# A change to a kernel

A Trainium2 kernel in raw Bass. Each change is traced through the code before it is run; then its result is given, and at the end why.

## The inputs

From the reference program:

~~~python
D_MODEL = 1024
BATCH = 1
SEQ = 1024
DEPTH = 1
DEC_BATCH = 8
DEC_SEQ = 8
PAST_LEN = 1024
PAGE_SIZE = 128
HEAD_DIM = 64
HEADS_PER_GROUP = 4
WINDOWS = (128, 512, 2048)
DILATIONS = (1, 4, 16)
N_GROUPS = len(WINDOWS)
N_ATTN_HEADS = N_GROUPS * HEADS_PER_GROUP
ATTN_WIDTH = N_ATTN_HEADS * HEAD_DIM
ATTN_OUT = HEADS_PER_GROUP * HEAD_DIM
ATTN_SCALE = HEAD_DIM ** -0.5
ROPE_THETA = 10000.0
CONV_WIDTH = 768
CONV_K = 3
IN_SPLITS = (ATTN_WIDTH, 2 * ATTN_WIDTH, 3 * ATTN_WIDTH,
             3 * ATTN_WIDTH + CONV_WIDTH, 3 * ATTN_WIDTH + 2 * CONV_WIDTH,
             3 * ATTN_WIDTH + 3 * CONV_WIDTH, 3 * ATTN_WIDTH + 3 * CONV_WIDTH + D_MODEL)
IN_WIDTH = 3 * ATTN_WIDTH + 3 * CONV_WIDTH + 2 * D_MODEL
N_KEYS = 128
N_EXPERTS = N_KEYS * N_KEYS
PEER_HEADS = 8
PEER_TOPK = 16
PEER_KEY_DIM = 256
PEER_BLOCK = 128
NORM_EPS = 1e-6
kernel_name = 'hybrid_dilated_swa_shortconv_peer_step'
_drawn_inputs = setup_inputs
def setup_inputs(seed: int = 0) -> dict:
    key = jax.random.key(seed)
    ks = iter(jax.random.split(key, 32))
    def nrm(shape, scale):
        return jax.random.normal(next(ks), shape, jnp.float32) * scale
    cache_len = [min(w, PAST_LEN) for w in WINDOWS]
    return {
        'x_prompt': nrm((BATCH, SEQ, D_MODEL), 1.0),
        'x_sample': nrm((DEC_BATCH, DEC_SEQ, D_MODEL), 1.0),
        'cache_kv0': nrm((DEPTH, DEC_BATCH, cache_len[0], 2, HEADS_PER_GROUP, HEAD_DIM), 1.0),
        'cache_kv1': nrm((DEPTH, DEC_BATCH, cache_len[1], 2, HEADS_PER_GROUP, HEAD_DIM), 1.0),
        'cache_kv2': nrm((DEPTH, DEC_BATCH, cache_len[2], 2, HEADS_PER_GROUP, HEAD_DIM), 1.0),
        'state_conv': nrm((DEPTH, DEC_BATCH, CONV_K - 1, CONV_WIDTH), 1.0),
        'c_prompt': nrm((BATCH, D_MODEL), 1.0),
        'c_sample': nrm((DEC_BATCH, D_MODEL), 1.0),
        'norm1_g': 1.0 + nrm((DEPTH, D_MODEL), 0.1),
        'norm2_g': 1.0 + nrm((DEPTH, D_MODEL), 0.1),
        'norm_f_g': 1.0 + nrm((D_MODEL,), 0.1),
        'w_ada': nrm((DEPTH, D_MODEL, 6 * D_MODEL), 0.5 * D_MODEL ** -0.5),
        'b_ada': nrm((DEPTH, 6 * D_MODEL), 0.02),
        'w_in': nrm((DEPTH, D_MODEL, IN_WIDTH), D_MODEL ** -0.5),
        'conv_w': nrm((DEPTH, CONV_K, CONV_WIDTH), CONV_K ** -0.5),
        'w_attn_o': nrm((DEPTH, ATTN_OUT, D_MODEL), ATTN_OUT ** -0.5),
        'w_conv_o': nrm((DEPTH, CONV_WIDTH, D_MODEL), CONV_WIDTH ** -0.5),
        'w_o': nrm((DEPTH, D_MODEL, D_MODEL), D_MODEL ** -0.5),
        'w_query': nrm((DEPTH, D_MODEL, PEER_HEADS * PEER_KEY_DIM), D_MODEL ** -0.5),
        'sub_keys': nrm((DEPTH, 2, N_KEYS, PEER_KEY_DIM // 2), (PEER_KEY_DIM // 2) ** -0.5),
        'expert_u': nrm((DEPTH, N_EXPERTS, D_MODEL), D_MODEL ** -0.5),
        'expert_v': nrm((DEPTH, N_EXPERTS, D_MODEL), PEER_HEADS ** -0.5),
    }
def setup_inputs(seed=0):
    import zlib
    import numpy as np
    out = dict(_drawn_inputs(seed))
    spreads = {}
    factors = {'cache_kv0': 4.717, 'cache_kv1': 4.689, 'cache_kv2': 6.475, 'norm2_g': 2.784}
    for name, (base, spread) in spreads.items():
        noise = np.random.default_rng([zlib.crc32(name.encode()), seed]).standard_normal(out[name].shape)
        drawn = base * np.exp(spread * noise) if base else spread * noise
        out[name] = __import__('jax').numpy.asarray(drawn.astype(out[name].dtype))
    for name, factor in factors.items():
        out[name] = (out[name] * factor).astype(out[name].dtype)
    return out
~~~

## The kernel

This version passes the check below. Parts that the changes do not touch are left out, as marked.

~~~python
from contextlib import ExitStack
import concourse.bass as bass
import numpy as np
from concourse import mybir
F32 = mybir.dt.float32
BF16 = mybir.dt.bfloat16
U32 = mybir.dt.uint32
ALU = mybir.AluOpType
ACT = mybir.ActivationFunctionType
AX = mybir.AxisListType.X
P = 128
D = 1024
DC = D // P
SEQ = 1024
NSEQ = 8
NEW = 8
NS = NSEQ * NEW
TOK = SEQ + NS
PT = SEQ // P
NT = PT + 1
PAST = 1024
HD = 64
# ... lines 23 to 28 left out
CW = 768
# ... lines 30 to 33 left out
C_Q, C_K, C_V, C_B = 0, AW, 2 * AW, 3 * AW
C_GA = 3 * AW + 3 * CW
C_GC = C_GA + D
HEADS = 8
KEYS = 128
TOPK = 16
# ... lines 40 to 42 left out
def rows_of(t):
    return P if t < PT else NS
# ... lines 45 to 92 left out
class Names:
# ... lines 94 to 100 left out
    def sb(self, name, shape, dt=F32):
        return self.ctx.enter_context(self.nc.sbuf_tensor(f"{self.name}_{name}", shape, dt))
    def ps(self, name, shape, dt=F32):
        return self.ctx.enter_context(self.nc.psum_tensor(f"{self.name}_{name}", shape, dt))
    def sem(self, name):
        self.used.append(self.nc.alloc_semaphore(f"{self.name}_{name}"))
        return self.used[-1]
    def sems(self, name, n):
        return [self.sem(f"{name}{i}") for i in range(n)]
def rep_rows(src, row0, rows, reps, stride, col, n):
    return bass.AP(src.tensor, src.offset + row0 * stride + col, [[stride, rows], [0, reps], [1, n]])
def ada(nc, io, keep):
    with ExitStack() as ctx:
        n = Names(nc, ctx, "ada")
        NQ = 1 + NSEQ
        W, NG, RING = 512, 6 * D // 512, 3
# ... lines 117 to 190 left out
def norm(nc, io, keep):
    with ExitStack() as ctx:
# ... lines 193 to 201 left out
        scaled, shifted, turned, kept = n.sem("scaled"), n.sem("shifted"), n.sem("turned"), n.sem("kept")
# ... lines 203 to 227 left out
        def _(act):
            act.wait_ge(eps_set, 1)
            for t in range(NT):
# ... lines 231 to 237 left out
                act.activation(rt[0:R, t:t + 1], ss[0:R, t:t + 1], ACT.Sqrt, bias=eps[0:R, :],
                               scale=1.0 / D).then_inc(rooted, 1)
# ... lines 240 to 268 left out
def qkv(nc, io, keep):
    with ExitStack() as ctx:
        n = Names(nc, ctx, "qkv")
        W, RING, ROT = 384, 3, 4
# ... lines 273 to 290 left out
        def store(eng, kv, t, j, a, b, src, sem):
            if t == PT:
                dst = io["kvs"][j][:, kv, a - j * 256:b - j * 256]
            else:
                first = (t * P) - (SEQ - CACHE_OUT[j])
                if first < 0:
                    return 0
                dst = io["kvp"][j][first:first + P, kv, a - j * 256:b - j * 256]
            eng.dma_start(dst, src).then_inc(sem, 16)
            return 1
        CACHE_OUT = tuple(min(x, SEQ) for x in WINDOWS)
# ... lines 302 to 318 left out
        def _(pool):
            for i in range(2 * NT, NR):
# ... lines 321 to 323 left out
                for j, a, b in heads(g):
                    at = a - (g % 2) * W
# ... lines 326 to 337 left out
        def _(pe):
            def turn(i):
                g, t = divmod(i, NT)
                R = rows_of(t)
                pe.wait_ge(rot_done, i + 1)
                if i >= 2:
                    pe.wait_ge(kept, i - 1)
                for j in range(3):
                    last = pe.transpose(psT[:, i % 2, j * P:j * P + R], rot[0:R, i % ROT, j * P:(j + 1) * P],
                                        keep["ident"][0:R, 0:R])
                last.then_inc(turned, 1)
# ... lines 349 to 391 left out
        def _(act):
            for i in range(NR):
# ... lines 394 to 398 left out
                dst = full[:, pr:pr + 3, t * P:(t + 1) * P] if t < PT else samp[:, pr:pr + 3, :]
                act.wait_ge(turned, i + 1)
                act.activation(dst, src, ACT.Copy).then_inc(kept, 1)
            for i in range(NR, NG * NT):
                g, t = divmod(i, NT)
                R = rows_of(t)
                at = (g - 4) * W
                dst = V[:, t, at:at + W] if t < PT else Vs[:, at:at + W]
                act.wait_ge(z_done, i + 1)
                act.activation(dst, psZ[0:R, i % 3, 0:W], ACT.Copy).then_inc(v_kept, 1)
def attend(nc, io, keep):
    with ExitStack() as ctx:
# ... lines 411 to 424 left out
        qT, kT, V, oT, ident = keep["qT"], keep["kT"], keep["V"], keep["oT"], keep["ident"]
        blocks = [key_blocks(it // SLOTS) for it in range(NI)]
        first = [0]
# ... lines 428 to 434 left out
        def _(pe):
            def scores(it):
                t, h = divmod(it, SLOTS)
                lane = HD * (h % 2)
                if it:
                    pe.wait_ge(expd, it)
                bl, at = blocks[it], 0
                while at < len(bl):
                    g, kb = bl[at]
                    run = 1
                    while at + run < len(bl) and bl[at + run][0] == g and (at + run) % 4:
                        run += 1
                    dst = psS[:, at * P:(at + run) * P]
                    m0 = mask_block(g, t, kb)
                    pe.matmul(dst, identb[:], mask[:, m0 * P:(m0 + run) * P], start=True, stop=False)
                    pair = 2 * g + h // 2
                    last = pe.matmul(dst, qT[lane:lane + HD, pair, t * P:(t + 1) * P],
                                     kT[lane:lane + HD, pair, kb * P:(kb + run) * P], start=False, stop=True)
                    at += run
                last.then_inc(scored, 1)
            def outputs(it):
# ... lines 456 to 459 left out
                def turn(j):
                    b = first[it] + j
                    if b >= 2:
                        pe.wait_ge(kept, b - 1)
                    for i in range(4 * j, min(4 * j + 4, len(bl))):
                        last = pe.transpose(psT[:, b % 2, (i % 4) * P:(i % 4 + 1) * P],
                                            prob[:, it % 2, i * P:(i + 1) * P], ident[:])
                    last.then_inc(turned, 1)
                def weigh(j):
                    b = first[it] + j
                    pe.wait_ge(kept, b + 1)
                    if it >= 2 and j == 0:
                        pe.wait_ge(scaled, it - 1)
                        if it % 2 and t and h == 1:
                            pe.wait_ge(o_kept, t)
                    for i in range(4 * j, min(4 * j + 4, len(bl))):
                        g, kb = bl[i]
                        last = pe.matmul(psO[:, it % 2, 0:HD], pT[:, b % TR, (i % 4) * P:(i % 4 + 1) * P],
                                         V[:, kb, (g * SLOTS + h) * HD:(g * SLOTS + h + 1) * HD],
                                         start=(i == 0), stop=(i == len(bl) - 1))
                    last.then_inc(summed, 1)
# ... lines 481 to 523 left out
        def _(act):
# ... lines 525 to 537 left out
            for it in range(NI):
# ... lines 539 to 545 left out
                act.activation(o[:, t % 2, h * HD:(h + 1) * HD], psO[:, it % 2, 0:HD], ACT.Copy,
                               scale=rden[:, it:it + 1]).then_inc(scaled, 1)
# ... lines 548 to 550 left out
def sampled(nc, io, keep):
    with ExitStack() as ctx:
        n = Names(nc, ctx, "smp")
        QB = 4
# ... lines 555 to 558 left out
        mask, S, pr = n.sb("mask", [P, SCOLS]), n.sb("S", [P, SCOLS]), n.sb("pr", [P, SCOLS])
# ... lines 560 to 562 left out
        k_in, v_in, mask_in = n.sems("k_loaded", 2), n.sems("v_loaded", QB), n.sem("mask_loaded")
# ... lines 564 to 569 left out
        qTs, kTs, Vs, oT, ident = keep["qTs"], keep["kTs"], keep["Vs"], keep["oT"], keep["ident"]
# ... lines 571 to 593 left out
        def _(pool):
            pool.memset(qz[:], 0.0).then_inc(q_clear, 1)
            pool.wait_ge(q_clear, 1)
            for r in range(2):
                if r:
                    pool.wait_ge(scored, 1)
                for g in range(GROUPS):
                    for b in range(QB):
                        for h in range(SLOTS):
                            lane, pair = HD * (h % 2), h // 2
                            at = b * 32 + h * NEW
# ... lines 605 to 612 left out
        def _(pe):
# ... lines 614 to 624 left out
            def scores(b):
                q, r = b % QB, b // QB
                pe.wait_ge(k_kept, NB6 * (b + 1))
                if q == 0:
                    pe.wait_ge(q_set, 48 * (r + 1))
                    if r:
                        pe.wait_ge(masked, 2)
                for pair in range(2):
                    for at, m, g in ((0, 4, 1), (4, 4, 2), (8, 1, 0)):
                        last = pe.matmul(psS[:, at * P:(at + m) * P], qz[:, g, q, pair, :],
                                         kTc[:, b % 2, pair, at * P:(at + m) * P],
                                         start=(q == 0 and pair == 0), stop=(q == QB - 1 and pair == 1))
                if q == QB - 1:
                    for g in range(GROUPS):
                        for q2 in range(QB):
                            for pair in range(2):
                                last = pe.matmul(psS[:, 3 * 512 + g * NS:3 * 512 + (g + 1) * NS],
                                                 qz[:, g, q2, pair, :], kTs[:, 2 * g + pair, :],
                                                 start=(q2 == 0 and pair == 0), stop=(q2 == QB - 1 and pair == 1))
                    last.then_inc(scored, 1)
                else:
                    last.then_inc(scored_part, 1)
            def outputs(r):
# ... lines 648 to 663 left out
                for q in range(QB):
                    pe.wait_ge(v_in[q], 64 * (r + 1))
                    for pair in range(2):
                        dst = psO[:, (2 * q + pair) * 32:(2 * q + pair + 1) * 32]
# ... lines 668 to 683 left out
        def _(dve):
            for r in range(2):
# ... lines 686 to 702 left out
                dve.tensor_tensor(S[:, SNEW:SCOLS], psS[:, 3 * 512:3 * 512 + GROUPS * NS], mask[:, SNEW:SCOLS],
                                  ALU.add).then_inc(masked, 1)
# ... lines 705 to 707 left out
                dve.tensor_scalar(nm[:, r:r + 1], mx[:, r:r + 1], -SCALE, None, ALU.mult).then_inc(negated, 1)
# ... lines 709 to 711 left out
                dve.tensor_scalar(pr[:], pr[:], rden[:, r:r + 1], None, ALU.mult).then_inc(normed, 1)
                for j in range(TB):
# ... lines 714 to 717 left out
                    else:
                        dve.tensor_copy(pT[:, 8, :], psT[:, j, 0:P]).then_inc(p_kept, 1)
                        dve.tensor_copy(pT[0:NS, 9:12, :].rearrange("p j c -> p (j c)"),
                                        psT[0:NS, j, P:4 * P]).then_inc(p_kept, 1)
                dve.wait_ge(summed, r + 1)
                for pair in range(2):
                    for e in range(2):
# ... lines 725 to 727 left out
                        at = SEQ + QB * r * NEW
                        dst = oT[lane:lane + HD, pair, at:at + QB * NEW].rearrange("p (q i) -> p q i", i=NEW)
                        dve.tensor_copy(dst, src).then_inc(o_kept, 1)
# ... lines 731 to 739 left out
def conv(nc, io, keep):
    with ExitStack() as ctx:
# ... lines 742 to 751 left out
        w_in, small_in = n.sems("w_loaded", 2), n.sem("state_loaded")
# ... lines 753 to 756 left out
        hT, zT, ident = keep["hT"], keep["zT"], keep["ident"]
# ... lines 758 to 760 left out
        def _(sp):
            for j in range(CT):
                if j >= 2:
                    sp.wait_ge(z_done, 3 * (j - 1))
                for s in range(3):
                    at = C_B + s * CW + j * P
                    sp.dma_start(w[:, j % 2, :, s, :], w_v[:, :, at:at + P]).then_inc(w_in[j % 2], 16)
# ... lines 768 to 799 left out
        def _(act):
            act.wait_ge(st_turned, 1)
            act.activation(stT[:].rearrange("p j c -> p (j c)"), psT[:, 0, 0:CT * RS], ACT.Copy).then_inc(st_kept, 1)
            for i in range(NI):
# ... lines 804 to 808 left out
                act.activation(cg[:, i % 2, 0:m], psZ[:, i % 2, 1, 0:m], ACT.Copy).then_inc(c_kept, 1)
            NTL = 2 + 2 * NSEQ
            act.wait_ge(t_turned, 1)
            act.activation(tailT[:, 0:512], psT[0:NTL, 0, :], ACT.Copy).then_inc(t_kept, 1)
            act.activation(tailT[:, 512:CW], psT[0:NTL, 1, 0:CW - 512], ACT.Copy).then_inc(t_kept, 1)
        @block.vector
        def _(dve):
# ... lines 816 to 819 left out
            for i in range(NI):
                j, s = divmod(i, 3)
                a, m = SEGS[s]
                if s < 2:
                    U = lambda d: up[:, j % 2, 2 + a - d:2 + a - d + m]
                    shape = lambda ap: ap
                else:
                    U = lambda d: us[:, j % 2, :, 2 - d:2 - d + NEW]
# ... lines 828 to 831 left out
                dve.tensor_tensor(U(0), shape(cg[:, i % 2, 0:m]), shape(psZ[:, i % 2, 2, 0:m]),
                                  ALU.mult).then_inc(u_done, 1)
# ... lines 834 to 837 left out
                dve.tensor_scalar(shape(y0[:, i % 2, 0:m]), U(2), stT[:, j, 2 * NSEQ:2 * NSEQ + 1], None,
                                  ALU.mult).then_inc(y_done, 1)
                dve.wait_ge(y_done, 3 * i + 1)
                dve.scalar_tensor_tensor(out=shape(y1[:, i % 2, 0:m]), in0=U(1), scalar=stT[:, j, 2 * NSEQ + 1:2 * NSEQ + 2],
                                         in1=shape(y0[:, i % 2, 0:m]), op0=ALU.mult, op1=ALU.add).then_inc(y_done, 1)
                dve.wait_ge(y_done, 3 * i + 2)
                dve.scalar_tensor_tensor(out=shape(y2[:, i % 2, 0:m]), in0=U(0), scalar=stT[:, j, 2 * NSEQ + 2:2 * NSEQ + 3],
                                         in1=shape(y1[:, i % 2, 0:m]), op0=ALU.mult, op1=ALU.add).then_inc(y_done, 1)
                dve.wait_ge(y_done, 3 * i + 3)
                dve.tensor_tensor(zT[:, j, a:a + m], y2[:, i % 2, 0:m], psZ[:, i % 2, 0, 0:m],
                                  ALU.mult).then_inc(gated, 1)
# ... lines 849 to 853 left out
def mix(nc, io, keep):
    with ExitStack() as ctx:
# ... lines 856 to 862 left out
        w_in = n.sems("w_loaded", 2)
        z_done, gates, weighed, mixed = n.sem("z"), n.sem("gates"), n.sem("weighed"), n.sem("mixed")
# ... lines 865 to 892 left out
        def _(act):
            for i in range(NI):
# ... lines 895 to 898 left out
                for q in range(2):
                    act.activation(sg[:, i % 2, q, 0:m], psZ[:, i % 2, 2 * q, 0:m], ACT.Sigmoid).then_inc(gates, 1)
        @block.vector
        def _(dve):
            for i in range(NI):
                j, s = divmod(i, 3)
                a, m = SEGS[s]
                dve.wait_ge(gates, 2 * (i + 1))
                if i >= 2:
                    dve.wait_ge(mixed, i - 1)
                for q in range(2):
                    dve.tensor_tensor(br[:, i % 2, q, 0:m], sg[:, i % 2, q, 0:m], psZ[:, i % 2, 2 * q + 1, 0:m],
                                      ALU.mult).then_inc(weighed, 1)
                dve.wait_ge(weighed, 2 * (i + 1))
                dve.tensor_tensor(mT[:, j, a:a + m], br[:, i % 2, 0, 0:m], br[:, i % 2, 1, 0:m],
                                  ALU.add).then_inc(mixed, 1)
def out(nc, io, keep):
    with ExitStack() as ctx:
        n = Names(nc, ctx, "out")
        w = n.sb("w", [P, DC, D])
        gate, x, y, x1 = n.sb("gate", [P, 2, D]), n.sb("x", [P, 2, D]), n.sb("y", [P, 2, D]), n.sb("x1", [P, 2, D])
        psM = n.ps("psM", [P, 2, D])
        w_in, x_in, rows_in = n.sems("w_loaded", 2), n.sems("x_loaded", 2), n.sem("rows_loaded")
        projected, gated, added, stored = n.sem("projected"), n.sem("gated"), n.sem("added"), n.sems("stored", 2)
# ... lines 923 to 938 left out
        def _(pool):
            for t in range(NT):
                R = rows_of(t)
# ... lines 942 to 946 left out
        def _(pe):
            for t in range(NT):
                R = rows_of(t)
# ... lines 950 to 959 left out
        def _(dve):
            dve.wait_ge(rows_in, 32)
            for t in range(NT):
                R = rows_of(t)
# ... lines 964 to 966 left out
                dve.tensor_tensor(y[0:R, t % 2, :], psM[0:R, t % 2, :], gate[0:R, t // PT, :],
                                  ALU.mult).then_inc(gated, 1)
# ... lines 969 to 972 left out
                dve.tensor_tensor(x1[0:R, t % 2, :], y[0:R, t % 2, :], x[0:R, t % 2, :], ALU.add).then_inc(added, 1)
def wait_apart(eng, sem, value, passed):
    eng.wait_ge(sem, value)
    if not isinstance(value, int):
        eng.sem_inc(passed, 1)
class Link:
    def __init__(self, eng, sem):
        self.eng, self.sem, self.n = eng, sem, 0
# ... lines 981 to 983 left out
    def wait(self):
        self.eng.wait_ge(self.sem, self.n)
    def restart(self):
        self.wait()
        self.eng.sem_clear(self.sem)
        self.n = 0
def peer(nc, io, keep):
# ... lines 991 to 1001 stand in the diff
        eps, ss, rt, rs, ssf, rtf, rsf = (small[:, i:i + 1] for i in range(7))
        qn, qT, sc, sc2 = (n.sb(x, [P, K2]) for x in ("qn", "qT", "sc", "sc2"))
        v12, i12 = n.sb("v12", [P, 2, TOPK]), n.sb("i12", [P, 2, TOPK], U32)
        cand, cand2 = n.sb("cand", [P, TOPK, TOPK]), n.sb("cand2", [P, TOPK, TOPK])
        best, pos, ab = n.sb("best", [P, TOPK]), n.sb("pos", [P, TOPK], U32), n.sb("ab", [P, 2, TOPK], U32)
# ... lines 1007 to 1018 stand in the diff
        sk_turned, eps_set = n.sem("sk_turned"), n.sem("eps_set")
        squared, rooted, scaled, shifted = n.sem("squared"), n.sem("rooted"), n.sem("scaled"), n.sem("shifted")
        turned, hT_kept = n.sem("turned"), n.sem("hT_kept")
        q_done, q_kept, qt_done, qt_kept = n.sem("q"), n.sem("q_kept"), n.sem("qt"), n.sem("qt_kept")
        s_done, s_kept = n.sem("s"), n.sem("s_kept")
# ... lines 1024 to 1031 stand in the diff
        ident = keep["ident"]
# ... lines 1033 to 1038 stand in the diff
                if after:
                    sp.wait_ge(scaled, t + 1)
                    sp.dma_start(xp[0:after, :], x1_rows(t + 1, after)).then_inc(xp_in, 16)
                if not isinstance(t, int) or t:
                    sp.wait_ge(y_done, t)
                    sp.dma_start(io["y_prompt"][bass.ds((t - 1) * P, P), :], y[:]).then_inc(stored, 16)
                sp.dma_start(xf[0:R, :], x1_rows(t, R)).then_inc(xf_in, 16)
# ... lines 1046 to 1056 left out
            with sp.Fori(1, PT - 1) as t:
                tile(t, P, P)
            sp.wait_ge(shifted, PT)
            load_rows(sp, io, gain, PT, 4 * D, row_in)
            load_rows(sp, io, shift, PT, 3 * D, row_in)
            tile(PT - 1, P, NS)
            sp.wait_ge(y_done, PT)
            load_rows(sp, io, gate2, PT, 5 * D, gate_in)
            tile(PT, NS)
            sp.wait_ge(y_done, NT)
            sp.dma_start(io["y_sample"], y[0:NS, :]).then_inc(stored, 16)
            sp.wait_ge(stored, 16 * NT)
        @block.gpsimd
# ... lines 1070 to 1090 stand in the diff
            with pool.Fori(1, S0 // 2) as q:
                step(2 * q, 0, P, P)
                step(2 * q + 1, 1, P, P)
            step(S0, 0, NS, P)
            step(S0 + 1, 1, NS, NS)
            with pool.Fori(S0 // 2 + 1, LAST // 2) as q:
                step(2 * q, 0, NS, NS)
                step(2 * q + 1, 1, NS, NS)
# ... lines 1099 to 1120 stand in the diff
                last.then_inc(s_done, 1)
            pe.wait_ge(const_in, 32)
            for i in range(2):
# ... lines 1124 to 1158 stand in the diff
                act.wait_ge(xp_in, 16 * (t + 1))
                act.activation(sq[0:R, :], xp[0:R, :], ACT.Square, accum_out=ss[0:R, :]).then_inc(squared, 1)
                act.wait_ge(squared, t + 1)
                act.activation(rt[0:R, :], ss[0:R, :], ACT.Sqrt, bias=eps[0:R, :], scale=1.0 / D).then_inc(rooted, 1)
                act.wait_ge(turned, t + 1)
                for i in range(2):
                    src = psT[:, i * 512:(i + 1) * 512].rearrange("p (c r) -> p c r", r=P)[:, :, 0:R]
                    act.activation(h2T[:, 4 * i:4 * i + 4, 0:R], src, ACT.Copy).then_inc(hT_kept, 1)
            def scores(j, R):
                act.wait_ge(q_done, j + 1)
                act.activation(qn[0:R, :], psQ[0:R, 0:KD], ACT.Copy).then_inc(q_kept, 1)
                act.wait_ge(qt_done, j + 1)
                src = psQT[:, 0:2 * P].rearrange("p (i r) -> p i r", r=P)[:, :, 0:R]
                act.activation(qT[:].rearrange("p (i r) -> p i r", r=P)[:, :, 0:R], src, ACT.Copy).then_inc(qt_kept, 1)
                act.wait_ge(s_done, j + 1)
                if not isinstance(j, int) or j:
                    act.wait_ge(best_neg, j)
                act.activation(sc[0:R, :], psS[0:R, 0:K2], ACT.Copy).then_inc(s_kept, 1)
            def gate(j, R):
                act.wait_ge(best_neg, j + 1)
                if not isinstance(j, int) or j:
                    act.wait_ge(gate_used, j)
                act.activation(eg[0:R, :], best[0:R, :], ACT.Exp, bias=nbest[0:R, :],
                               accum_out=dg[0:R, :]).then_inc(gate_exp, 1)
            def final(t, R):
                act.wait_ge(x2_done, t + 1)
                act.activation(sq[0:R, :], x2[0:R, :], ACT.Square, accum_out=ssf[0:R, :]).then_inc(f_squared, 1)
# ... lines 1186 to 1200 stand in the diff
                    final(t - 1, P)
            act.wait_ge(eps_set, 1)
            act.wait_ge(sk_turned, 1)
# ... lines 1204 to 1213 stand in the diff
            link = Link(dve, own)
            def prep(t, R):
                dve.wait_ge(row_in, 32 if R == P else 64)
                dve.wait_ge(rooted, t + 1)
                link(dve.reciprocal(rs[0:R, :], rt[0:R, :]))
                link.wait()
                dve.scalar_tensor_tensor(out=m[0:R, :], in0=xp[0:R, :], scalar=rs[0:R, :], in1=gain[0:R, :],
# ... lines 1221 to 1232 stand in the diff
                    link(dve.max_index(i12[0:R, i, 0:8], v12[0:R, i, 0:8], a))
                    link(dve.match_replace(b, v12[0:R, i, 0:8], a, LOW))
                halves(second)
                halves(lambda i, a, b: link(dve.max(v12[0:R, i, 8:16], b)))
                halves(lambda i, a, b: link(dve.max_index(i12[0:R, i, 8:16], v12[0:R, i, 8:16], b)))
                c, c2 = (x[0:R].rearrange("p a b -> p (a b)") for x in (cand, cand2))
                link(dve.tensor_tensor(cand[0:R], v12[0:R, 0, :].unsqueeze(2).broadcast_to([R, TOPK, TOPK]),
                                       v12[0:R, 1:2, :].broadcast_to([R, TOPK, TOPK]), ALU.add))
                link.wait()
                link(dve.max(best[0:R, 0:8], c))
                link.wait()
                link(dve.max_index(pos[0:R, 0:8], best[0:R, 0:8], c))
                link(dve.match_replace(c2, best[0:R, 0:8], c, LOW))
                link.wait()
                link(dve.max(best[0:R, 8:16], c2))
                link.wait()
                dve.tensor_scalar(nbest[0:R, :], best[0:R, 0:1], -1.0, None, ALU.mult).then_inc(best_neg, 1)
                link(dve.max_index(pos[0:R, 8:16], best[0:R, 8:16], c2))
                link.wait()
                link(dve.tensor_scalar(ab[0:R, 0, :], pos[0:R, :], 4, None, ALU.logical_shift_right))
                link(dve.tensor_scalar(ab[0:R, 1, :], pos[0:R, :], 15, None, ALU.bitwise_and))
                link.wait()
                shape = [R, 2, TOPK, TOPK]
                link(dve.tensor_tensor(eq[0:R], ab[0:R].unsqueeze(3).broadcast_to(shape),
                                       iota[0:R].unsqueeze(1).unsqueeze(1).broadcast_to(shape), ALU.is_equal))
                link.wait()
                link(dve.tensor_tensor(pick[0:R], eq[0:R], i12[0:R].unsqueeze(2).broadcast_to(shape), ALU.mult))
# ... lines 1260 to 1274 stand in the diff
                dve.wait_ge(xf_in, 16 * (t + 1))
                dve.tensor_tensor(x2[0:R, :], m[0:R, :], xf[0:R, :], ALU.add).then_inc(x2_done, 1)
                dve.wait_ge(f_rooted, t + 1)
                link(dve.reciprocal(rsf[0:R, :], rtf[0:R, :]))
                link.wait()
                if not isinstance(t, int) or t:
                    dve.wait_ge(stored, 16 * t)
                dve.scalar_tensor_tensor(out=y[0:R, :], in0=x2[0:R, :], scalar=rsf[0:R, :], in1=gainf[0:R, :],
                                         op0=ALU.mult, op1=ALU.mult).then_inc(y_done, 1)
            def dot(s, k, R):
# ... lines 1285 to 1300 stand in the diff
                link.wait()
                link(dve.tensor_scalar(g2[0:R, :], g1[0:R, :], 0.044715, 1.0, ALU.mult, ALU.add))
                link.wait()
                link(dve.tensor_tensor(g1[0:R, :], g2[0:R, :], a, ALU.mult))
                link.wait()
                dve.tensor_scalar(g3[0:R, :], g1[0:R, :], -50.0, None, ALU.max).then_inc(gelu_in, 1)
                dve.wait_ge(gelu_exp, s + 1)
                link(dve.tensor_scalar(g1[0:R, :], g4[0:R, :], 1.0, None, ALU.add))
                link.wait()
                link(dve.reciprocal(g2[0:R, :], g1[0:R, :]))
# ... lines 1311 to 1354 stand in the diff
        top = Names(nc, whole, "keep")
        keep = {"ident": top.sb("ident", [P, P])}
        ada(nc, io, keep)
        with ExitStack() as front:
# ... lines 1359 to 1362 left out
            with ExitStack() as heads:
                s = Names(nc, heads, "smp")
                keep["qTs"], keep["kTs"] = s.sb("qTs", [P, 6, NS]), s.sb("kTs", [P, 6, NS])
                keep["Vs"] = s.sb("Vs", [NS, AW])
# ... lines 1367 to 1382 left out
def kernel(x_prompt, x_sample, cache_kv0, cache_kv1, cache_kv2, state_conv, c_prompt, c_sample, norm1_g, norm2_g,
           norm_f_g, w_ada, b_ada, w_in, conv_w, w_attn_o, w_conv_o, w_o, w_query, sub_keys, expert_u, expert_v):
    import concourse.bacc as bacc
    from concourse.bass_utils import run_bass_kernel_spmd
    a = {
        "x_prompt": x_prompt[0], "x_sample": x_sample.reshape(NS, D), "state_conv": state_conv.reshape(2 * NSEQ, CW),
# ... lines 1389 to 1391 left out
        "sub_keys": sub_keys[0], "expert_u": expert_u[0], "expert_v": expert_v[0],
# ... lines 1393 to 1398 left out
    io = {k: nc.dram_tensor(f"in_{k}", v.shape, F32, kind="ExternalInput").ap() for k, v in a.items()}
    io["cache"] = [io[f"cache{g}"] for g in range(GROUPS)]
    outs = []
    def output(shape):
        outs.append(f"out_{len(outs)}")
        return nc.dram_tensor(outs[-1], shape, F32, kind="ExternalOutput").ap()
    io["y_prompt"], io["y_sample"] = output((SEQ, D)), output((NS, D))
    io["kvp"] = [output((min(w, SEQ), 2, SLOTS * HD)) for w in WINDOWS]
    io["conv_prompt"] = output((2, CW))
    io["kvs"] = [output((NS, 2, SLOTS * HD)) for _ in WINDOWS]
    io["conv_sample"] = output((2 * NSEQ, CW))
    io["mod"] = nc.dram_tensor("mod_rows", (1 + NSEQ, 6 * D), F32, kind="Internal").ap()
    io["x1"] = nc.dram_tensor("x_after_mixing", (TOK, D), F32, kind="Internal").ap()
# ... lines 1412 to 1416 left out
~~~

## The check

Each version is built for the chip and then run in the instruction-level simulator with its race detector on. The run must end, and the outputs must be finite and agree with the reference within bounds. A version can fail by a data race, a semaphore race, a deadlock, NaN or inf, wrong values, a read of memory that it has not written, or a refusal by the build. The simulator fills memory that was never written with NaN and refuses most reads of bytes that still belong to an earlier tile.

## Change 1, to the kernel above

~~~diff
--- before.py
+++ after.py
@@ -991,11 +991,12 @@
     with ExitStack() as ctx:
         n = Names(nc, ctx, "peer")
         U, K2 = 8, 2 * KEYS
+        V2, HALF = U // 2, TOPK // 2
         LAST = NT * HEADS
-        AHEAD = HEADS - 1
         wq, sk, skT = n.sb("wq", [P, DC, HEADS * KD]), n.sb("sk", [P, 2, P]), n.sb("skT", [P, 2, P])
         gain, shift, gate2, gainf = (n.sb(x, [P, D]) for x in ("gain", "shift", "gate2", "gainf"))
         xp, xf, m, h2n, h2 = (n.sb(x, [P, D]) for x in ("xp", "xf", "m", "h2n", "h2"))
+        diag = n.sb("diag", [P, HALF, P])
         sq, x2, acc, y = (n.sb(x, [P, D]) for x in ("sq", "x2", "acc", "y"))
         h2T = n.sb("h2T", [P, DC, P])
         small = n.sb("small", [P, 8])
@@ -1007,12 +1008,13 @@
         eq, pick, sel = (n.sb("eq", [P, 2, TOPK, TOPK]), n.sb("pick", [P, 2, TOPK, TOPK]), n.sb("sel", [P, 2, TOPK]))
         iota = n.sb("iota", [P, TOPK])
         nbest, eg, dg, rg = n.sb("nbest", [P, 1]), n.sb("eg", [P, TOPK]), n.sb("dg", [P, 1]), n.sb("rg", [P, 1])
-        found, gates = n.sb("found", [P, (HEADS + 1) * TOPK], U32), n.sb("gates", [P, HEADS * TOPK])
+        gates = n.sb("gates", [P, 2, TOPK])
         idx_u, idx_v = n.sb("idx_u", [P, 2, TOPK], U32), n.sb("idx_v", [P, 2, TOPK], U32)
         act_, g1, g2, g3, g4 = (n.sb(x, [P, TOPK]) for x in ("act", "g1", "g2", "g3", "g4"))
         coef = n.sb("coef", [P, 2, TOPK])
-        rows_u, rows_v = n.sb("rows_u", [P, U, D]), n.sb("rows_v", [P, U, D])
+        rows_u, rows_v = n.sb("rows_u", [P, U, D]), n.sb("rows_v", [P, 2, V2, D])
         psT = n.ps("psT", [P, DC * P])
+        psA = n.ps("psA", [P, D])
         psQ, psQT, psS = n.ps("psQ", [P, 512]), n.ps("psQT", [P, 512]), n.ps("psS", [P, 512])
         const_in, wq_in, row_in, gate_in = n.sem("const_loaded"), n.sem("wq_loaded"), n.sem("rows_loaded"), n.sem("gate_loaded")
         xp_in, xf_in, stored = n.sem("xp_loaded"), n.sem("xf_loaded"), n.sem("stored")
@@ -1024,8 +1026,9 @@
         pool_passed, pe_passed, dve_passed = n.sem("pool_passed"), n.sem("pe_passed"), n.sem("dve_passed")
         best_neg, gate_exp, gate_used = n.sem("best_neg"), n.sem("gate_exp"), n.sem("gate_used")
         u_named, v_named = n.sem("u_named"), n.sem("v_named")
-        u_in, v_in = n.sems("u_in", U), n.sems("v_in", U)
-        u_free, v_free = n.sem("u_free"), n.sem("v_free")
+        u_in, v_in = n.sems("u_in", U), [n.sems("v_even_in", V2), n.sems("v_odd_in", V2)]
+        u_free, v_even_free, v_odd_free = n.sem("u_free"), n.sem("v_even_free"), n.sem("v_odd_free")
+        coef_set, diag_set, acc_read = n.sem("coef_set"), n.sem("diag_set"), n.sem("acc_read")
         gelu_in, gelu_exp = n.sem("gelu_in"), n.sem("gelu_exp")
         x2_done, f_squared, f_rooted, y_done = n.sem("x2"), n.sem("f_squared"), n.sem("f_rooted"), n.sem("y_done")
         own = n.sem("own")
@@ -1033,6 +1036,32 @@
         block = ctx.enter_context(nc.Block())
         def x1_rows(t, R):
             return io["x1"][bass.ds(t * P, R), :]
+        def rows_before(t, kind):
+            if isinstance(t, int) and t == 0 and kind == 0:
+                return 0
+            return NS if isinstance(t, int) and t == PT and kind else P
+        def next_rows(t):
+            if isinstance(t, int) and t >= PT - 1:
+                return NS if t == PT - 1 else 0
+            return P
+        def rows_of_job(t, kind, ahead):
+            if kind + ahead >= HEADS:
+                return next_rows(t)
+            return rows_of(t) if isinstance(t, int) else P
+        def walk(eng, step):
+            def tile(t):
+                step(t, 0, 0, 0)
+                step(t, 1, 1, 1)
+                with eng.Fori(1, 3) as p:
+                    step(t, 2, 2 * p, 0)
+                    step(t, 3, 2 * p + 1, 1)
+                step(t, 6, 6, 0)
+                step(t, 7, 7, 1)
+            tile(0)
+            with eng.Fori(1, PT - 1) as t:
+                tile(t)
+            tile(PT - 1)
+            tile(PT)
         @block.sync
         def _(sp):
             def tile(t, R, after=None):
@@ -1070,21 +1099,26 @@
         def _(pool):
             pool.memset(eps, EPS).then_inc(eps_set, 1)
             passed = pool_passed
-            def rows(table, s, i, R, idx, dst, named, free, landed):
-                if i == 0:
-                    wait_apart(pool, named, s + 1, passed)
-                wait_apart(pool, free, TOPK * s + 4 * i + 4, passed)
-                for k in range(4 * i, 4 * i + 4):
-                    pool.indirect_dma_start(
-                        out=dst[0:R, k % U, :], out_offset=None, in_=table,
-                        in_offset=bass.IndirectOffsetOnAxis(ap=idx[0:R, k:k + 1], axis=0)
-                    ).then_inc(landed[k % U], 16)
+            def gather(table, idx, k, R, dst, landed):
+                pool.indirect_dma_start(
+                    out=dst, out_offset=None, in_=table,
+                    in_offset=bass.IndirectOffsetOnAxis(ap=idx[0:R, k:k + 1], axis=0)).then_inc(landed, 16)
             def step(s, b, RU, RV):
                 for i in range(TOPK // 4):
                     if RU:
-                        rows(io["expert_u"], s, i, RU, idx_u[:, b], rows_u, u_named, u_free, u_in)
+                        if i == 0:
+                            wait_apart(pool, u_named, s + 1, passed)
+                        wait_apart(pool, u_free, TOPK * s + 4 * i + 4, passed)
+                        for k in range(4 * i, 4 * i + 4):
+                            gather(io["expert_u"], idx_u[:, b], k, RU, rows_u[0:RU, k % U, :], u_in[k % U])
                     if RV:
-                        rows(io["expert_v"], s - 1, i, RV, idx_v[:, 1 - b], rows_v, v_named, v_free, v_in)
+                        if i == 0:
+                            wait_apart(pool, v_named, s, passed)
+                        wait_apart(pool, v_even_free, HALF * (s - 1) + 2 * i + 2, passed)
+                        wait_apart(pool, v_odd_free, HALF * (s - 1) + 2 * i + 2, passed)
+                        for k in range(4 * i, 4 * i + 4):
+                            gather(io["expert_v"], idx_v[:, 1 - b], k, RV,
+                                   rows_v[0:RV, k % 2, k // 2 % V2, :], v_in[k % 2][k // 2 % V2])
             S0 = PT * HEADS
             step(0, 0, P, 0)
             step(1, 1, P, P)
@@ -1099,22 +1133,24 @@
             step(LAST, 0, 0, NS)
         @block.tensor
         def _(pe):
+            def wait(sem, value):
+                wait_apart(pe, sem, value, pe_passed)
             def turn(t, R):
-                pe.wait_ge(shifted, t + 1)
+                wait(shifted, t + 1)
                 for k in range(DC):
                     last = pe.transpose(psT[:, k * P:k * P + R], h2n[0:R, k * P:(k + 1) * P], ident[0:R, 0:R])
                 last.then_inc(turned, 1)
             def query(j, h, R):
-                pe.wait_ge(s_kept, j + 1)
+                wait(s_kept, j + 1)
                 for k in range(DC):
                     last = pe.matmul(psQ[0:R, 0:KD], h2T[:, k, 0:R], wq[:, k, bass.ds(h * KD, KD)],
                                      start=(k == 0), stop=(k == DC - 1))
                 last.then_inc(q_done, 1)
-                pe.wait_ge(q_kept, j + 1)
+                wait(q_kept, j + 1)
                 for i in range(2):
                     last = pe.transpose(psQT[:, i * P:i * P + R], qn[0:R, i * P:(i + 1) * P], ident[0:R, 0:R])
                 last.then_inc(qt_done, 1)
-                pe.wait_ge(qt_kept, j + 1)
+                wait(qt_kept, j + 1)
                 for i in range(2):
                     last = pe.matmul(psS[0:R, i * KEYS:(i + 1) * KEYS], qT[:, i * P:i * P + R], skT[:, i, :],
                                      start=True, stop=True)
@@ -1124,35 +1160,39 @@
                 last = pe.transpose(psQ[:, i * P:(i + 1) * P], sk[:, i, :], ident[:])
             last.then_inc(sk_turned, 1)
             pe.wait_ge(wq_in, 32)
-            with pe.Fori(0, PT) as t:
-                turn(t, P)
-                wait_apart(pe, hT_kept, 2 * (t + 1), pe_passed)
-                with pe.Fori(0, HEADS) as h:
-                    query(t * HEADS + h, h, P)
-            turn(PT, NS)
-            pe.wait_ge(hT_kept, 2 * NT)
-            for h in range(HEADS):
-                query(PT * HEADS + h, h, NS)
-        def job_rows(t, h):
-            if isinstance(t, int) and t == PT:
-                return NS if h == 0 else None
-            return NS if isinstance(t, int) and t == PT - 1 and h else P
-        def next_rows(t):
-            if isinstance(t, int) and t >= PT - 1:
-                return NS if t == PT - 1 else None
-            return P
-        def walk(eng, step):
-            def tile(t):
-                step(t, 0, 0, 0)
-                step(t, 1, 1, 1)
-                with eng.Fori(1, HEADS // 2) as p:
-                    step(t, 2, 2 * p, 0)
-                    step(t, 3, 2 * p + 1, 1)
-            tile(0)
-            with eng.Fori(1, PT - 1) as t:
-                tile(t)
-            tile(PT - 1)
-            tile(PT)
+            def add_row(s, i, R, first):
+                wait(diag_set, HALF * s + i + 1)
+                wait(v_in[1][i % V2], 16 * (2 * s + i // V2 + 1))
+                for c in range(2):
+                    last = pe.matmul(psA[0:R, c * 512:(c + 1) * 512], diag[0:R, i, 0:R],
+                                     rows_v[0:R, 1, i % V2, c * 512:(c + 1) * 512],
+                                     start=(first and i == 0), stop=False, skip_group_check=True)
+                last.then_inc(v_odd_free, 1)
+            def step(t, kind, h, b):
+                s = t * HEADS + h
+                RV = rows_before(t, kind)
+                first = kind == 1
+                if first and not (isinstance(t, int) and t == 0):
+                    wait(acc_read, t)
+                for i in range(HALF // 2):
+                    if RV:
+                        add_row(s - 1, i, RV, first)
+                if kind == 6 and next_rows(t):
+                    turn(t + 1, next_rows(t))
+                    wait(hT_kept, 2 * (t + 2))
+                R = rows_of_job(t, kind, 2)
+                if R:
+                    query(s + 2, h + 2 if kind < 6 else kind - 6, R)
+                for i in range(HALF // 2, HALF):
+                    if RV:
+                        add_row(s - 1, i, RV, first)
+            turn(0, P)
+            pe.wait_ge(hT_kept, 2)
+            query(0, 0, P)
+            query(1, 1, P)
+            walk(pe, step)
+            for i in range(HALF):
+                add_row(LAST - 1, i, NS, False)
         @block.scalar
         def _(act):
             def prep(t, R):
@@ -1186,15 +1226,25 @@
                 act.wait_ge(f_squared, t + 1)
                 act.activation(rtf[0:R, :], ssf[0:R, :], ACT.Sqrt, bias=eps[0:R, :],
                                scale=1.0 / D).then_inc(f_rooted, 1)
+            def spread(s, b, R):
+                act.wait_ge(coef_set, s + 1)
+                for i in range(HALF):
+                    if i == 0 and not (isinstance(s, int) and s == 0):
+                        act.wait_ge(v_odd_free, V2 + HALF * s)
+                    act.activation(diag[0:R, i, 0:R], ident[0:R, 0:R], ACT.Copy,
+                                   scale=coef[0:R, b, 2 * i + 1:2 * i + 2]).then_inc(diag_set, 1)
             def step(t, kind, h, b):
                 s = t * HEADS + h
                 R = rows_of(t) if isinstance(t, int) else P
-                if job_rows(t, kind):
-                    gate(s + AHEAD, job_rows(t, kind))
-                if next_rows(t):
-                    if kind == 0:
-                        prep(t + 1, next_rows(t))
-                    scores(s + AHEAD + 1, next_rows(t))
+                RV, R1, R2 = rows_before(t, kind), rows_of_job(t, kind, 1), rows_of_job(t, kind, 2)
+                if RV:
+                    spread(s - 1, 1 - b, RV)
+                if R1:
+                    gate(s + 1, R1)
+                if kind == 6 and next_rows(t):
+                    prep(t + 1, next_rows(t))
+                if R2:
+                    scores(s + 2, R2)
                 act.wait_ge(gelu_in, s + 1)
                 act.activation(g4[0:R, :], g3[0:R, :], ACT.Exp, scale=-GELU).then_inc(gelu_exp, 1)
                 if kind == 0 and not (isinstance(t, int) and t == 0):
@@ -1204,10 +1254,10 @@
             act.activation(skT[:].rearrange("p i k -> p (i k)"), psQ[:, 0:2 * P], ACT.Copy).then_inc(s_kept, 1)
             prep(0, P)
             scores(0, P)
-            for j in range(AHEAD):
-                gate(j, P)
-                scores(j + 1, P)
+            gate(0, P)
+            scores(1, P)
             walk(act, step)
+            spread(LAST - 1, 1, NS)
             final(PT, NS)
         @block.vector
         def _(dve):
@@ -1221,12 +1271,11 @@
                                          op0=ALU.mult, op1=ALU.mult).then_inc(scaled, 1)
                 dve.wait_ge(scaled, t + 1)
                 dve.tensor_tensor(h2n[0:R, :], m[0:R, :], shift[0:R, :], ALU.add).then_inc(shifted, 1)
-            def experts(j, h, R):
+            def experts(j, b, R):
                 def halves(f):
                     for i in range(2):
                         f(i, sc[0:R, i * KEYS:(i + 1) * KEYS], sc2[0:R, i * KEYS:(i + 1) * KEYS])
                     link.wait()
-                place = HEADS if isinstance(h, int) and h == 0 else h
                 wait_apart(dve, s_kept, j + 2, dve_passed)
                 halves(lambda i, a, b: link(dve.max(v12[0:R, i, 0:8], a)))
                 def second(i, a, b):
@@ -1260,15 +1309,18 @@
                 link.wait()
                 link(dve.tensor_reduce(sel[0:R], pick[0:R], AX, ALU.add))
                 link.wait()
-                link(dve.scalar_tensor_tensor(out=found[0:R, bass.ds(place * TOPK, TOPK)], in0=sel[0:R, 0, :],
-                                              scalar=float(KEYS), in1=sel[0:R, 1, :], op0=ALU.mult, op1=ALU.add))
+                dve.scalar_tensor_tensor(out=idx_u[0:R, b, :], in0=sel[0:R, 0, :], scalar=float(KEYS),
+                                         in1=sel[0:R, 1, :], op0=ALU.mult, op1=ALU.add).then_inc(u_named, 1)
                 dve.wait_ge(gate_exp, j + 1)
                 link(dve.reciprocal(rg[0:R, :], dg[0:R, :]))
                 link.wait()
-                dve.tensor_scalar(gates[0:R, bass.ds(h * TOPK, TOPK)], eg[0:R, :], rg[0:R, :], None,
+                dve.tensor_scalar(gates[0:R, b, :], eg[0:R, :], rg[0:R, :], None,
                                   ALU.mult).then_inc(gate_used, 1)
             def final(t, R):
-                dve.wait_ge(v_free, U + TOPK * HEADS * (t + 1))
+                dve.wait_ge(v_even_free, V2 + HALF * HEADS * (t + 1))
+                dve.wait_ge(v_odd_free, V2 + HALF * HEADS * (t + 1))
+                dve.tensor_tensor(acc[0:R, :], acc[0:R, :], psA[0:R, :], ALU.add).then_inc(acc_read, 1)
+                dve.wait_ge(acc_read, t + 1)
                 dve.wait_ge(gate_in, 32 if R == P else 48)
                 link(dve.tensor_tensor(m[0:R, :], acc[0:R, :], gate2[0:R, :], ALU.mult))
                 link.wait()
@@ -1285,16 +1337,19 @@
                 dve.wait_ge(u_in[k % U], 16 * (2 * s + k // U + 1))
                 dve.tensor_tensor_reduce(rows_u[0:R, k % U, :], rows_u[0:R, k % U, :], h2[0:R, :], 1.0, 0.0, ALU.mult, ALU.add,
                                          act_[0:R, k:k + 1]).then_inc(u_free, 1)
-            def weigh(s, k, R, b, first):
-                dve.wait_ge(v_in[k % U], 16 * (2 * s + k // U + 1))
+            def add_row(s, i, R, b, first):
+                if i == 0:
+                    dve.wait_ge(coef_set, s + 1)
+                dve.wait_ge(v_in[0][i % V2], 16 * (2 * s + i // V2 + 1))
+                c = coef[0:R, b, 2 * i:2 * i + 1]
                 if first:
-                    dve.tensor_scalar(acc[0:R, :], rows_v[0:R, k % U, :], coef[0:R, b, k:k + 1], None,
-                                      ALU.mult).then_inc(v_free, 1)
+                    dve.tensor_scalar(acc[0:R, :], rows_v[0:R, 0, i % V2, :], c, None,
+                                      ALU.mult).then_inc(v_even_free, 1)
                     return
-                dve.wait_ge(v_free, U + TOPK * s + k)
-                dve.scalar_tensor_tensor(out=acc[0:R, :], in0=rows_v[0:R, k % U, :], scalar=coef[0:R, b, k:k + 1],
-                                         in1=acc[0:R, :], op0=ALU.mult, op1=ALU.add).then_inc(v_free, 1)
-            def coefs(s, h, R, b):
+                dve.wait_ge(v_even_free, V2 + HALF * s + i)
+                dve.scalar_tensor_tensor(out=acc[0:R, :], in0=rows_v[0:R, 0, i % V2, :], scalar=c,
+                                         in1=acc[0:R, :], op0=ALU.mult, op1=ALU.add).then_inc(v_even_free, 1)
+            def coefs(s, R, b):
                 a = act_[0:R, :]
                 dve.wait_ge(u_free, U + TOPK * (s + 1))
                 link(dve.tensor_tensor(g1[0:R, :], a, a, ALU.mult))
@@ -1311,44 +1366,43 @@
                 link.wait()
                 link(dve.tensor_tensor(g1[0:R, :], g2[0:R, :], a, ALU.mult))
                 link.wait()
-                link(dve.tensor_tensor(coef[0:R, b, :], g1[0:R, :], gates[0:R, bass.ds(h * TOPK, TOPK)], ALU.mult))
-                link.wait()
+                if not isinstance(s, int) or s >= 2:
+                    dve.wait_ge(diag_set, HALF * (s - 1))
+                dve.tensor_tensor(coef[0:R, b, :], g1[0:R, :], gates[0:R, b, :], ALU.mult).then_inc(coef_set, 1)
             def step(t, kind, h, b):
                 s = t * HEADS + h
                 at = isinstance(t, int)
                 R = rows_of(t) if at else P
-                RV = P if at and t == PT and kind == 0 else R
+                RV, R1 = rows_before(t, kind), rows_of_job(t, kind, 1)
                 if kind == 0:
                     dve.wait_ge(u_free, U + TOPK * s)
                     dve.wait_ge(shifted, t + 1)
                     link(dve.tensor_copy(h2[0:R, :], h2n[0:R, :]))
+                link.restart()
+                if R1:
+                    experts(s + 1, 1 - b, R1)
                 dve.wait_ge(u_named, s + 1)
-                dve.tensor_copy(idx_v[:, b, :], idx_u[:, b, :]).then_inc(v_named, 1)
-                dve.tensor_copy(idx_u[:, 1 - b, :], found[:, bass.ds((h + 1) * TOPK, TOPK)]).then_inc(u_named, 1)
-                link.restart()
-                if job_rows(t, kind):
-                    hj = HEADS - 1 if kind == 0 else h - 1
-                    experts(s + AHEAD, hj, job_rows(t, kind))
-                if kind == 0 and next_rows(t):
+                if not isinstance(s, int) or s >= 2:
+                    dve.wait_ge(v_odd_free, V2 + HALF * (s - 1))
+                dve.tensor_copy(idx_v[0:R, b, :], idx_u[0:R, b, :]).then_inc(v_named, 1)
+                if kind == 6 and next_rows(t):
                     prep(t + 1, next_rows(t))
                 for k in range(TOPK):
                     dot(s, k, R)
-                    if not (at and t == 0 and kind == 0):
-                        weigh(s - 1, k, RV, 1 - b, kind == 1 and k == 0)
-                coefs(s, h, R, b)
+                    if RV and k % 2 == 0:
+                        add_row(s - 1, k // 2, RV, 1 - b, kind == 1 and k == 0)
+                coefs(s, R, b)
                 if kind == 0 and not (at and t == 0):
                     final(t - 1, P)
             dve.memset(coef[:], 0.0).then_inc(u_free, U)
-            dve.memset(act_[:], 0.0).then_inc(v_free, U)
+            dve.memset(act_[:], 0.0).then_inc(v_even_free, V2)
+            dve.memset(g4[:], 0.0).then_inc(v_odd_free, V2)
             dve.wait_ge(const_in, 32)
             prep(0, P)
-            for j in range(AHEAD):
-                experts(j, j, P)
-            link.wait()
-            dve.tensor_copy(idx_u[:, 0, :], found[:, HEADS * TOPK:(HEADS + 1) * TOPK]).then_inc(u_named, 1)
+            experts(0, 0, P)
             walk(dve, step)
-            for k in range(TOPK):
-                weigh(LAST - 1, k, NS, 1, False)
+            for i in range(HALF):
+                add_row(LAST - 1, i, NS, 1, False)
             final(PT, NS)
 def layer(nc, io):
     with ExitStack() as whole:
~~~

### Trace

1. The hunks in order:
   - Allocation: adds `diag` [P,8,128], drops `found`, makes `gates` [P,2,16], splits `rows_v` into [P,2,4,D] by parity, adds `psA` [P,1024].
   - Semaphores: `v_in` by parity; `v_even_free`/`v_odd_free` replace `v_free`; new `coef_set`, `diag_set`, `acc_read`.
   - Helpers: `rows_before`, `next_rows`, `rows_of_job` and `walk` (kinds 0, 1, looped 2/3, then 6, 7).
   - Pool: inline U and V gathers.
   - PE: waits go through `wait_apart`; `add_row` accumulates odd rows into `psA`; queries run two jobs ahead.
   - ACT: `spread` builds diagonals; gates run one ahead, scores two, `prep` moves to kind 6.
   - DVE: `experts` writes `idx_u[b]`; even rows go to `acc`; `final` adds `psA`.

2. Space. PSUM: `psT` 2 banks, `psA` 2, `psQ`, `psQT`, `psS` one each: 7 of 8. SBUF grows by 4096 for `diag`, less 576 for `found` and 384 for `gates`. The large tensors sum to 204800 bytes (`wq` 65536, row rings 65536, the rest 73728); small ones and `ident` add about 2.2 KiB, so near 207000 of about 212,800 usable. It fits by more than 5 KiB.

3. Operands. `pe.matmul(psA[0:R, c*512:...], diag[0:R, i, 0:R], rows_v[0:R, 1, ...])` has K=R, M=R, N=512 fp32, one bank each, starting at partition 0. The result is coef times row, because off-diagonals are 0 times a finite scale. `final` has a single PSUM input, `psA`. The operands are legal.

4. Accumulation group. `start=(first and i == 0)` is true at kind 1, job 8t, for each of the two banks. Jobs 8t+1 to 8t+6 follow at h = 2 to 7, and job 8t+7 at kind 0 of the next tile with `first` false. Does another PE write share those banks? The transposes and queries use `psT`, `psQ`, `psQT`, `psS`, so nothing else clears the bits. `stop` is never true; the Trainium skill says `last_mm` has no effect and a synchronised mid-group read is allowed. At tile PT kind 1, M=64 restarts two quadrants, and only those are read.

5. V ring. Pool at job s-1, i waits both frees at `HALF*(s-1)+2*i+2`. Each starts at 4. Even row e needs 4+8(s-1)+e-3 = 8(s-1)+e+1; with e=2i+1 that is the awaited value. Trip s=1, i=0: 2, met by the initial 4. i=2: 6, two frees from this job. Landing wait `16*(2*s+i//V2+1)` is 16 then 32 at s=0: two gathers per slot per job, the second held by the free. `v_odd_free` is incremented by DVE (+4) and later PE, but PE's first increment follows a gather that waited on that +4, so those increments are ordered.

6. Index lifetime. DVE step s writes `idx_u[1-b]` for job s+1. Are job s-1's gathers finished with that half? All sixteen `u_in` waits in `dot` passed in step s-1. `idx_v[b]` last served job s-2: its even gathers were awaited by DVE in step s-1, its odd ones by `dve.wait_ge(v_odd_free, V2 + HALF * (s - 1))`, which counts jobs 0 to s-2. The copy's source is covered by `u_named >= s+1`. Closed on both halves.

7. `coef` and `diag`. Coefs of job s overwrite half b, read by `spread(s-2)`; `diag_set >= 8(s-1)` covers exactly jobs through s-2. `spread(s)` overwrites all eight diagonals after `v_odd_free >= 4+8s`, so all of job s-1 has been multiplied. PE waits `8s+i+1` before each diagonal. DVE's own read waits `coef_set`. `gates[b]` is written one step before `coefs` reads it, with later DVE completions awaited between.

8. Ordinary-step deadlock, s=10. DVE `experts(11)` needs `s_kept` 13, from `scores(11)` in ACT step 9. Then `best_neg` 12 releases ACT `gate(11)`, which releases `gate_exp`. ACT `spread(9)` beforehand needs `coef_set` 10 and `v_odd_free` 4+72, both ends of step 9. PE's first four rows need pool i=0,1, whose U wait is at most 16s+8 = 8+16s, already met without step-10 dots. PE then runs `query(12)`, which ACT serves in `scores(12)`. DVE even rows 6,7 need pool i=3, hence only PE's first four odd rows. No cycle.

9. Tile change, kind 6. ACT `prep(t+1)` waits `turned`, which waits `shifted`, which DVE sets before its dots; DVE's preceding wait is for job s-2, finished in PE step s-1. PE's four rows before `turn` need only pool i=0,1. Does the new `h2T` overwrite one still in use? Head 7's query ran at kind 5, so PE's ordered `turned` follows it. Kind 6 then queries head 0 of tile t+1. SP loads `xp` after `scaled` of tile t, a tile earlier. For samples, `row_in` 64 follows `shifted` = PT, set at tile PT-2 kind 6, before it is needed at tile PT-1 kind 6.

10. `final(t-1)` at kind 0. It needs `v_odd_free` 4+64t, the end of PE kind 0; ACT has already served the query, and pool needs no later dot. PE kind 1 waits `acc_read >= t`, set by this read, so `psA` is neither overwritten early nor accessed by two engines together. The sum is read back after `acc_read` t.

11. Link counts across loops. Each step restarts the count. The entry to kind 2 is from kind 1 or kind 3, both with `experts` plus `coefs`, so the traced counts are equal; kind 0 enters the tile loop from kind 7 both times. Kind 7 of tile PT lacks `experts` but is straight-line.

12. Ends and row counts. `rows_before(PT, 0)` is P, matching pool `step(S0, 0, NS, P)`. Jobs 64 and 65 are prepared with NS at tile PT-1 kinds 6 and 7. The last job is 71: pool `step(LAST, 0, 0, NS)`, `spread(LAST - 1, 1, NS)` and DVE's tail rows all use half 1, and PE's tail rows read `diag`. Then `final` needs 4+576 on both frees, which equals what is incremented.

13. Remaining doubt. `add_row` on DVE can place three register-valued waits in a row, and PE's waits were deliberately set apart; the builder's limits are not shown, and earlier DVE code places two together. Moving half the fp32 sum to PE changes only rounding.

14. Weighing. No fault was found. The riskiest new access is DVE's read of `psA` beside PE accumulation; `wait(acc_read, t)` and the `v_odd_free` wait close it. The forecast is a pass, with residual risk in unseen builder rules.

Verdict before the run: it passes the check (chance of passing: 80 in 100).

### Result

The version passed the check.

## Why change 1 passed

A near version failed with a data race:

~~~text
RaceCondition: Single-core race (core 0)
WRITE(peer_idx_v) without proper synchronization with prior op READ(peer_idx_v) that updates peer_v_odd_in3 to 32, but this WRITE only waited on peer_v_odd_in3 >= 16.
Prior Instruction I-6861 :  PL DMACopy out=[dt.float32@peer_rows_v_set+7168:[[8192, 128], [1, 1024]]] in=[dt.float32@in_expert_v_set:[[1024, 16384], [1, 1024]], dt.uint32@peer_idx_v_set+15:[[32, 128], [1, 1]], R[Pool_last_index_6859]] queue=qPoolDynamic mode=Copy oob_is_err=True cce_op=AluOpType.bypass single_packet=False ant_dge_precooked=False  update:S[peer_v_odd_in3]+=16
[cut]
~~~

From that version to this one:

~~~diff
--- before.py
+++ after.py
@@ -1339,4 +1339,6 @@
                                          act_[0:R, k:k + 1]).then_inc(u_free, 1)
             def add_row(s, i, R, b, first):
+                if i == 0:
+                    dve.wait_ge(coef_set, s + 1)
                 dve.wait_ge(v_in[0][i % V2], 16 * (2 * s + i // V2 + 1))
                 c = coef[0:R, b, 2 * i:2 * i + 1]
@@ -1368,5 +1370,4 @@
                     dve.wait_ge(diag_set, HALF * (s - 1))
                 dve.tensor_tensor(coef[0:R, b, :], g1[0:R, :], gates[0:R, b, :], ALU.mult).then_inc(coef_set, 1)
-                dve.wait_ge(coef_set, s + 1)
             def step(t, kind, h, b):
                 s = t * HEADS + h
@@ -1378,10 +1379,11 @@
                     dve.wait_ge(shifted, t + 1)
                     link(dve.tensor_copy(h2[0:R, :], h2n[0:R, :]))
-                dve.wait_ge(u_named, s + 1)
-                dve.tensor_copy(idx_v[0:R, b, :], idx_u[0:R, b, :]).then_inc(v_named, 1)
-                dve.wait_ge(v_named, s + 1)
                 link.restart()
                 if R1:
                     experts(s + 1, 1 - b, R1)
+                dve.wait_ge(u_named, s + 1)
+                if not isinstance(s, int) or s >= 2:
+                    dve.wait_ge(v_odd_free, V2 + HALF * (s - 1))
+                dve.tensor_copy(idx_v[0:R, b, :], idx_u[0:R, b, :]).then_inc(v_named, 1)
                 if kind == 6 and next_rows(t):
                     prep(t + 1, next_rows(t))
~~~

The tightest place is the write of `idx_v[0:R, b, :]` in step s. That half last named job s-2, and Pool's odd gathers read it until they land.

`dve.wait_ge(v_odd_free, V2 + HALF * (s - 1))` keeps this right. At s=2 it asks for 4+8=12: the initial 4 plus eight PE increments, all of job 0. PE's last row waited `v_in[1][3]` at 16*(0+1+1)=32 before its matmul.

The near version lacked that line. Its message names a gather reading `peer_idx_v_set+15`, index k=15 of half 0, into rows offset 7168 = 4096+3*1024, odd slot 3. It raises `peer_v_odd_in3` to 32, while the write was ordered only after 16. That 16 likely came through Pool: its i=3 gathers waited `v_odd_free` 8, hence PE's row 3, and DVE awaited the even gathers issued after that.

Moving the copy behind `experts(s + 1, ...)` also orders most steps: at s=2 `experts(3)` waits for `gate_exp` 4, and ACT's `gate(3)` follows `spread(1)`, which waits for `v_odd_free` 12. It would not suffice alone, because the last step, s=71, runs no `experts`, and there the new wait is what orders the write (read from the code, not run).

The rule comes from the message and from the Trainium skill's DMA page: the full completion increment of that gather shows it is done, and the landings of even rows issued before it do not order it.

The trace in hindsight. The forecast was right. Step 6 decided it: it asked who had finished with `idx_v[b]`, split even from odd gathers, and quoted the `v_odd_free` wait that the near version lacked.

Step 9 is false in "Head 7's query ran at kind 5": no kind 5 exists. That query is issued at h=5 under `step(t, 3, 2 * p + 1, 1)`, kind 3; the ordering drawn from it stands.

The pass settles step 13's doubt, for this build and simulator, about three register-valued waits in a row on DVE. Nothing was run on a chip.

To carry over. When a gather stream is split between two consuming engines, check that rewriting its index buffer waits for both consumers' full counts for the job that last used that half.
